# A change to a kernel

A Trainium2 kernel in Tile. Each change is traced through the code before it is run; then its result is given, and at the end why.

## The inputs

From the reference program:

~~~python
D_MODEL = 2048
BATCH = 1
SEQ = 512
DEPTH = 2
MEM_TOKENS = 256
EPS = 1e-6
ROPE_THETA = 10000.0
Q_BLOCK = 128
MLA_HEADS = D_MODEL // 256
QK_NOPE_DIM = 128
QK_ROPE_DIM = 64
QK_HEAD_DIM = QK_NOPE_DIM + QK_ROPE_DIM
V_HEAD_DIM = 128
Q_LORA_RANK = D_MODEL // 4
KV_LORA_RANK = D_MODEL // 8
MLA_WIDTH = MLA_HEADS * V_HEAD_DIM
CONV_WIDTH = D_MODEL // 4
CONV_K = 3
MEM_HEADS = 4
MEM_HEAD_DIM = D_MODEL // 16
MEM_WIDTH = MEM_HEADS * MEM_HEAD_DIM
MIX_WIDTH = MLA_WIDTH + CONV_WIDTH + MEM_WIDTH
IN_SPLITS = (Q_LORA_RANK, KV_LORA_RANK, QK_ROPE_DIM, CONV_WIDTH, CONV_WIDTH, CONV_WIDTH, MEM_WIDTH, MIX_WIDTH)
IN_COLS = Q_LORA_RANK + KV_LORA_RANK + QK_ROPE_DIM + 3 * CONV_WIDTH + MEM_WIDTH + MIX_WIDTH
kernel_name = "hybrid_mla_shortconv_memory_encoder"
_drawn_inputs = setup_inputs
def setup_inputs(seed: int = 0) -> dict:
    key = jax.random.key(seed)
    ks = jax.random.split(key, 16)
    f32 = jnp.float32
    def w(k, shape, fan_in):
        return jax.random.normal(k, shape, f32) * (fan_in ** -0.5)
    def gain(k, shape):
        return 1.0 + 0.02 * jax.random.normal(k, shape, f32)
    x = jax.random.normal(ks[0], (BATCH, SEQ, D_MODEL), f32)
    mem = jax.random.normal(ks[1], (BATCH, MEM_TOKENS, D_MODEL), f32)
    offset = jax.random.randint(ks[2], (BATCH, 1), 0, 4096, dtype=jnp.int32)
    positions = (offset + jnp.arange(SEQ, dtype=jnp.int32)[None, :]).astype(jnp.int32)
    return {
        "x": x,
        "mem": mem,
        "positions": positions,
        "pre_norm_g": gain(ks[3], (DEPTH, D_MODEL)),
        "w_in": w(ks[4], (DEPTH, D_MODEL, IN_COLS), D_MODEL),
        "q_norm_g": gain(ks[5], (DEPTH, Q_LORA_RANK)),
        "w_uq": w(ks[6], (DEPTH, Q_LORA_RANK, MLA_HEADS * QK_HEAD_DIM), Q_LORA_RANK),
        "kv_norm_g": gain(ks[7], (DEPTH, KV_LORA_RANK)),
        "w_ukv": w(ks[8], (DEPTH, KV_LORA_RANK, MLA_HEADS * (QK_NOPE_DIM + V_HEAD_DIM)), KV_LORA_RANK),
        "conv_w": w(ks[9], (DEPTH, CONV_K, CONV_WIDTH), CONV_K),
        "mem_norm_g": gain(ks[10], (DEPTH, D_MODEL)),
        "w_mk": w(ks[11], (DEPTH, D_MODEL, MEM_WIDTH), D_MODEL),
        "w_mv": w(ks[12], (DEPTH, D_MODEL, MEM_WIDTH), D_MODEL),
        "w_o": w(ks[13], (DEPTH, MIX_WIDTH, D_MODEL), MIX_WIDTH),
        "post_norm_g": gain(ks[14], (DEPTH, D_MODEL)),
    }
def setup_inputs(seed=0):
    import zlib
    import numpy as np
    out = dict(_drawn_inputs(seed))
    spreads = {}
    factors = {'q_norm_g': 8.0, 'kv_norm_g': 8.0, 'mem_norm_g': 8.0}
    for name, (base, spread) in spreads.items():
        noise = np.random.default_rng([zlib.crc32(name.encode()), seed]).standard_normal(out[name].shape)
        drawn = base * np.exp(spread * noise) if base else spread * noise
        out[name] = __import__('jax').numpy.asarray(drawn.astype(out[name].dtype))
    for name, factor in factors.items():
        out[name] = (out[name] * factor).astype(out[name].dtype)
    return out
~~~

## The kernel

This version passes the check below. Parts that the changes do not touch are left out, as marked.

~~~python
import concourse.bass as bass
import concourse.tile as tile
from concourse import mybir
from concourse.masks import make_identity
F32 = mybir.dt.float32
F32R = mybir.dt.float32r
I32 = mybir.dt.int32
AF = mybir.ActivationFunctionType
ALU = mybir.AluOpType
AX = mybir.AxisListType
P = 128
D = 2048
S = 512
KT = D // P
NT = S // P
MT = 256
# ... lines 17 to 34 left out
def inv_two_pi_parts(n, bits=12):
# ... lines 36 to 39 left out
    for _ in range(n):
# ... lines 41 to 45 left out
        parts.append(float(part))
# ... lines 47 to 52 left out
class Unit:
    def __init__(self, key, loads=None, more=None, sums=(), then=(), place=None, alloc=None, gain=None, parts=1):
        self.key = key
        self.loads = loads or {}
        self.more = more
        self.sums, self.then = sums, then
        self.place = place
        self.alloc = alloc
        self.gain = gain
        self.parts = parts
class Program:
# ... lines 64 to 70 left out
    def begin_loads(self, n):
        def f():
            self.early = n
            self.load(n)
# ... lines 75 to 77 left out
    def add(self, fn, units=(), room=0.0, ahead=None):
        self.steps.append((list(units), fn, room, self.ahead if ahead is None else ahead))
    def defer(self, cost, fn):
        self.queue.append((cost, fn))
# ... lines 82 to 87 left out
    def run(self):
# ... lines 89 to 92 left out
        at = {"load": 0, "prep": 0}
        users = {}
        for c, u in enumerate(seq):
            users.setdefault(u.key, []).append(c)
        after = {a: b for cs in users.values() for a, b in zip(cs, cs[1:])}
# ... lines 98 to 107 left out
        def load(upto):
            upto = max(upto, self.early)
            while at["load"] < min(upto, len(seq)):
                u = seq[at["load"]]
                for key, srcs in u.loads.items():
                    t = u.place() if u.place else raw.tile([P, 1024], F32, tag="raw", name=f"wr{len(tiles)}")
                    off = 0
                    for src in srcs:
                        off = move(nc.sync, t, off, src)
                    tiles[key] = t[:, :off]
                at["load"] += 1
# ... lines 119 to 121 left out
        self.load = load
        def prep(upto):
            while at["prep"] < min(upto, len(seq)):
                c = at["prep"]
                load(c + 1)
                while first_more and first_more[0] <= c + self.more_ahead:
                    load(first_more[0] + 1)
# ... lines 129 to 135 left out
                if u.alloc is None:
                    hi = hip.tile([P, 1024], F32R, tag="wh", name=f"wh{c}")
                    lo = lop.tile([P, 1024], F32R, tag="wl", name=f"wl{c}")
                else:
                    hi, lo = u.alloc()
                if u.gain is None:
# ... lines 142 to 145 left out
                else:
                    gains = u.gain()
                    for k, g in enumerate(gains):
                        h = slice(k * (n // len(gains)), (k + 1) * (n // len(gains)))
                        nc.scalar.activation(hi[:, h], src[:, h], AF.Copy, scale=g)
                        nc.vector.scalar_tensor_tensor(lo[:, h], src[:, h], g, hi[:, h].bitcast(F32),
                                                       op0=ALU.mult, op1=ALU.subtract)
# ... lines 153 to 160 left out
        for units, fn, room, ahead in self.steps:
            n = len(units)
            if n:
                load(c + n + self.ahead + self.loads_ahead)
# ... lines 165 to 172 left out
def encoder(tc, x, xt, mem, memt, positions, columns, w_in, q_norm_g, w_uq, kv_norm_g, w_ukv,
# ... lines 174 to 176 left out
    depth = w_in.shape[0]
# ... lines 178 to 188 left out
    dram = pool("dram", space=bass.MemoryType.DRAM)
    pr = Program(nc, raw_p, hi_p, lo_p)
    add = pr.add
    G = {}
# ... lines 193 to 198 left out
    def slab(name, dt=F32):
        return slabs.tile([P, D], dt, tag="slab", name=nm(name))
# ... lines 201 to 212 left out
    def rsqrt_mean(ssq, n, w=1, more=EPS, on=None):
        ms = small(w, "ms")
        (on or nc.gpsimd).tensor_scalar(ms, ssq, 1.0 / n, more, op0=ALU.mult, op1=ALU.add)
# ... lines 216 to 220 left out
    def setup():
# ... lines 222 to 231 left out
        G.update(ident=identr.bitcast(F32), identr=identr, mhalf=mhalf, junk=const.tile([P, 512], mybir.dt.bfloat16, name="junk"))
        n = KT * depth
        cols = const.tile([P, 2 * n + 12 * depth], F32, name="cols")
        nc.scalar.dma_start(cols, columns)
        for l in range(depth):
            G[f"g1_{l}"] = cols[:, l * KT:(l + 1) * KT]
            G[f"gm_{l}"] = cols[:, n + l * KT:n + (l + 1) * KT]
# ... lines 239 to 245 left out
    def tables():
        n = NT * HALF
        v = {}
        def begin():
            v["scr"] = slab("ropescr").rearrange("p (i n) -> p i n", n=n)
# ... lines 251 to 260 left out
        def term(hi, part):
            def g():
# ... lines 263 to 265 left out
                nc.vector.scalar_tensor_tensor(f, a, part, v["ti"], op0=ALU.mult, op1=ALU.subtract)
# ... lines 267 to 291 left out
        pr.defer(1.4, begin)
        for k in range(4, -1, -1):
            for hi in (False, True):
                pr.defer(0.8, term(hi, parts[k]))
        pr.defer(1.6, wave(0.0))
        pr.defer(1.8, wave(0.25))
    LEFT = {"P1": "A11", "P2": "A12", "P3": "S4", "P4": "A22", "P5": "S1", "P6": "S2", "P7": "S3"}
    class Left:
        def __init__(self, by_tokens):
            self.by_tokens = by_tokens
            self.ops = {}
        def split(self, name, p, src):
            t = self.ops[name, p] = slab(f"{name}{p}", F32R)
            c = src.shape[-1]
            split_to(t[:, :1024].rearrange("p (k c) -> p k c", c=c), t[:, 1024:].rearrange("p (k c) -> p k c", c=c), src)
        def there(self, name, kt, tt):
            return (name, tt if self.by_tokens else kt // 4) in self.ops
        def stationary(self, name, kt, tt):
            if self.by_tokens:
                t, o = self.ops[name, tt], kt * P
            else:
                t, o = self.ops[name, kt // 4], (kt % 4) * 256 + tt * P
            return t[:, o:o + P], t[:, 1024 + o:1024 + o + P]
    def combine(left, p, a11, a12, a21, a22):
        def put_off(fn, *args, **kw):
            pr.defer(1.2, lambda: fn(*args, **kw))
        def split(name, src):
            pr.defer(1.2, lambda: left.split(name, p, src))
        put_off(nc.vector.tensor_tensor, a22, a22, a21, op=ALU.subtract)
        split("S1", a22)
        put_off(nc.vector.scalar_tensor_tensor, a22, a22, -1.0, a11, op0=ALU.mult, op1=ALU.subtract)
# ... lines 323 to 327 left out
    def combine_turned(left, x):
        u = slab("sums").rearrange("p (a k c) -> p a k c", a=2, k=4)
# ... lines 330 to 332 left out
        def split(name, p, src):
            pr.defer(1.2, lambda: left.split(name, p, src))
        def negated(name, p, src):
            t = left.ops[name, p] = slab(f"{name}{p}", F32R)
            hi, lo = (t[:, o:o + 1024].rearrange("p (k c) -> p k c", k=4) for o in (0, 1024))
            nc.scalar.activation(hi, src, AF.Copy, scale=-1.0)
            nc.vector.scalar_tensor_tensor(lo, src, -1.0, hi.bitcast(F32), op0=ALU.mult, op1=ALU.subtract)
        def sum_of(o, a, b, op):
            pr.defer(1.2, lambda: nc.vector.tensor_tensor(o, a, b, op=op))
# ... lines 342 to 348 left out
        for p in two:
            pr.defer(1.2, lambda p=p: negated("S2", p, u[:, p]))
# ... lines 351 to 365 left out
    def group(left, key, w, block, slot, passes, final, hold=None, by_two=False, direct=None):
# ... lines 367 to 371 left out
        def place():
            if len(kept) % 2 == 0:
                kept.append(slab("B12"))
                return kept[-1][:, :1024]
            kept.append(None)
            return kept[-2][:, 1024:]
        def unit(q, c):
            def of(name, loads=(), more=None, sums=(), then=(), **kw):
                at = {"B11": (0, 0), "B12": (0, 1), "B21": (1, 0), "B22": (1, 1)}
                k = lambda n: (key, n, c)
                return Unit(k(name), {k(to): [block(*at[n], c)] for to, n in loads}, more and block(*at[more], c),
                            [(k(a), k(b)) for a, b in sums], [(k(a), k(b)) for a, b in then], **kw)
            if q == "P1":
                return of("P1" if apart else "T", [("P1" if apart else "T", "B11")])
            if q == "P2":
                return of("P2", [("P2", "B21")])
            if q == "P4":
                return of("T", more="B21", alloc=hold)
            if late:
                return {"P5": lambda: of("T", [("B12", "B12")], sums=[("T", "B12")], place=place),
                        "P6": lambda: of("T", [("B22", "B22")], sums=[("T", "B22")]),
                        "P3": lambda: of("B22", then=[("B12", "B22")]),
                        "P7": lambda: of("B12")}[q]()
            if passes is STEADY and q == "P5":
                return of("T", [("B12", "B12")], sums=[("T", "B12")])
            return {"P5": lambda: of("T", [("T", "B11")] if apart else [], more="B12"), "P6": lambda: of("T", more="B22"),
                    "P3": lambda: of("B22", [("B22", "B22")]), "P7": lambda: of("B22", more="B12")}[q]()
        plus = lambda o, a, b: nc.vector.tensor_tensor(o, a, b, op=ALU.add)
        def ended(q, tt):
# ... lines 401 to 429 left out
            elif q == "P7":
                if apart:
                    nc.vector.scalar_tensor_tensor(s[1, 1], ps, -1.0, s[1, 1], op0=ALU.mult, op1=ALU.subtract)
                    plus(s[1, 0], s[1, 0], ps)
                else:
                    nc.scalar.copy(s[1, 1], ps)
                    nc.vector.scalar_tensor_tensor(s[1, 1], s[1, 1], -1.0, s[1, 0], op0=ALU.mult, op1=ALU.subtract)
# ... lines 437 to 450 left out
        def products(q, c, tt, ops):
            hi, lo = (a.rearrange("p (j c) -> p j c", j=2) for a in ops)
            pr.until(lambda: left.there(LEFT[q], 2 * c, tt))
# ... lines 454 to 457 left out
        def step(q, c):
            def f(*ops):
                if c == 0:
                    banks_for(q)
                for tt in range(2):
                    products(q, c, tt, ops[0])
                    if c == 3:
                        ended(q, tt)
            return f
        def two(q, c):
            def f(*ops):
                banks_for(q)
                for tt in range(2):
                    for d in range(2):
                        products(q, c + d, tt, ops[d])
            return f
        def whole(q):
            def f(*ops):
                banks_for(q)
                for tt in range(2):
                    for c in range(4):
                        products(q, c, tt, ops[c])
# ... lines 480 to 489 left out
        for k, names in enumerate(passes):
            if names == ["P4"] and hold:
                out.append([(whole("P4"), [unit("P4", c) for c in range(4)], 4.0)])
                continue
            steps = [(step(q, c), [unit(q, c)], room(q, c)) for c in range(4) for q in names]
            if names == ["P7"] and hold:
                steps[1:] = [s + (4,) for s in steps[1:]]
            if by_two and k == 0:
                steps[:2] = [(two(names[0], 0), [unit(names[0], c) for c in range(2)], 0.0, 1)]
            out.append(steps)
        return out
    def turned_load(h, g):
        X = G["X"][h][g] = slab("X").rearrange("p (k c) -> p k c", c=256)
        nc.sync.dma_start(X.rearrange("p k c -> p (k c)"), xt[h, g])
    def row_load(key, src, t):
        def f():
            G[key, t] = slab("rows")
            nc.sync.dma_start(G[key, t], src[t * P:(t + 1) * P, :])
        return f
    def row_squares(key, t, ssq):
        def f():
            rows = G.pop((key, t))
            if t % 2 == 0:
                G[key, "ssq"] = small(NT, "ssq4")
            nc.scalar.activation(rows, rows, AF.Square, accum_out=G[key, "ssq"][:, t % 2:t % 2 + 1])
            if t % 2:
                ms = G.pop((key, "ssq"))[:, :2]
                nc.vector.tensor_scalar(ms, ms, 1.0 / D, EPS, op0=ALU.mult, op1=ALU.add)
                nc.gpsimd.tensor_tensor(ssq, ms, G["mhalf"][:, :2], op=ALU.pow)
        return f
    def factor_row(name, ps, r):
        row = G[name] = scrap("row", 256)
        wide = scrap("wide", 256).rearrange("p (t c) -> p t c", c=P)
        nc.vector.tensor_copy(wide, r.rearrange("p (t o) -> p t o", o=1).broadcast_to([P, 2, P]))
        for t in range(2):
            nc.tensor.transpose(ps[:, t * P:(t + 1) * P], wide[:, t], G["ident"])
        nc.vector.tensor_copy(row, ps[:, :256])
    def turned_gain(h, g, a):
# ... lines 528 to 533 stand in the diff
        nc.vector.tensor_tensor(X, X, r, op=ALU.mult)
    def transpose_rows(l, t, src, quarters=range(4), on=None):
        if quarters[0] == 0:
            G[f"hT{t}"] = slab("hT").rearrange("p (k c) -> p k c", c=P)
        hT = G[f"hT{t}"]
        g = G[f"g1_{l}"].rearrange("p (k o) -> p k o", o=1)
        for q in quarters:
            ps = bank("hps")
            for j in range(4):
                nc.tensor.transpose(ps[:, j * P:(j + 1) * P], src[:, (4 * q + j) * P:(4 * q + j + 1) * P], G["ident"])
            if (on or (nc.vector if t < 2 else nc.scalar)) is nc.vector:
                nc.vector.tensor_tensor(hT[:, 4 * q:4 * q + 4, :], ps.rearrange("p (j c) -> p j c", j=4),
                                        g[:, 4 * q:4 * q + 4, :].broadcast_to([P, 4, P]), op=ALU.mult)
            else:
                for j in range(4):
                    nc.scalar.activation(hT[:, 4 * q + j, :], ps[:, j * P:(j + 1) * P], AF.Copy,
                                         scale=g[:, 4 * q + j, :])
    def left_half(tt, halves=(0, 1)):
        hT = G[f"hT{tt}"]
        for h in halves:
            G["left"].split(("A11", "A12")[h], tt, hT[:, 8 * h:8 * h + 8, :])
    def right_half(tt):
        a, b = G.pop(f"hT{tt}"), G.pop(f"hT{tt + 2}")
        left = G["left"]
        pr.defer(1.2, lambda: left.split("A22", tt, b[:, 8:, :]))
        combine(left, tt, a[:, :8, :], a[:, 8:, :], b[:, :8, :], b[:, 8:, :])
    def projection(l):
        def block(cols, w):
            def f(h, j, c):
                r = h * 1024 + c * 256
                return w_in[l, r:r + 256, cols[j]:cols[j] + w].rearrange("(a p) c -> p a c", p=P)
            return f
        C = {}
        def own(*names):
            def f():
                for n in names:
                    C[n] = slab(n).rearrange("p (t c) -> p t c", t=NT)
# ... lines 571 to 573 left out
        def fin_u(i, j, tt):
# ... lines 575 to 577 left out
            if C[key] == 2:
                nc.vector.tensor_tensor(C["gc"][:, t, :], C["gc"][:, t, :], C["xi"][:, t, :], op=ALU.mult)
        def fin_g(i, j, tt):
# ... lines 581 to 585 left out
            if C[key] == 2:
                nc.vector.tensor_tensor(C["gb"][:, t, :], C["gb"][:, t, :], C["gg"][:, t, :], op=ALU.mult)
        def own_lat():
            two = [slab("lat") for _ in range(2)]
# ... lines 590 to 593 left out
        gs = [
# ... lines 595 to 601 left out
        return C, gs, owns
    def mem_kt(kt, sl=slice(None)):
        return tuple(t.rearrange("p (k c) -> p k c", c=256)[:, kt % 8, sl] for t in G["mT"][kt // 8])
    def mem_steps(l):
        def unit(name, w, kp):
            return Unit((name, l, kp), {(name, l, kp): [w[kp * 256:(kp + 1) * 256, :].rearrange("(a p) c -> p a c", p=P)]},
                        parts=2 if (name, l, kp) == ("mk", 0, 0) else 1)
        def turned(kp):
            def place():
                if kp % 4 == 0:
                    G.setdefault("mT", []).append((slab("mH", F32R), slab("mL", F32R)))
                return tuple(t[:, (kp % 4) * 512:(kp % 4 + 1) * 512] for t in G["mT"][kp // 4])
            return Unit(("mT", l, kp), {("mT", l, kp): [memt[:, 2 * kp:2 * kp + 2, :]]}, alloc=place,
                        gain=lambda: [G[f"gm_{l}"][:, 2 * kp + a:2 * kp + a + 1] for a in range(2)])
        def keys(kp):
            def f(*ops):
                wk = ops[-1]
                if kp == 0:
                    G["mk"] = [bank("mk") for _ in range(4)]
                    G["mv"] = [bank("mv") for _ in range(2)]
                kh, kl = (a.rearrange("p (j c) -> p j c", j=2) for a in wk)
                for j in range(2):
                    for i in range(4):
                        mm3(G["mk"][i][:, :MT], (kh[:, j, i * P:(i + 1) * P], kl[:, j, i * P:(i + 1) * P]),
                            mem_kt(2 * kp + j), kp == 0 and j == 0, kp == 7 and j == 1)
            return f
        def values(kp):
            def f(wv):
                vh, vl = (a.rearrange("p (j c) -> p j c", j=2) for a in wv)
                for t in range(2):
                    for j in range(2):
                        mm3(G["mv"][t], mem_kt(2 * kp + j, slice(t * P, (t + 1) * P)), (vh[:, j, :], vl[:, j, :]),
                            kp == 0 and j == 0, kp == 7 and j == 1)
                if kp == 7:
                    G.pop("mT")
            return f
        return [s for kp in range(8) for s in ((keys(kp), [turned(kp)] * (l == 0) + [unit("mk", w_mk[l], kp)], 0.8),
                                               (values(kp), [unit("mv", w_mv[l], kp)], 0.8))]
    def kept_away(n, l):
        d = G[n + "d"] = dram.tile([P, D], F32, name=f"{n}d{l}")
        nc.gpsimd.dma_start(d, G.pop(n).rearrange("p a b c -> p (a b c)").bitcast(F32))
    def values_out(l):
        vm = G["Vm"] = slab("Vm", F32R).rearrange("p (s t c) -> p s t c", s=2, t=2)
        for t in range(2):
            r = G["rm"][:, t:t + 1]
            nc.scalar.activation(vm[:, 0, t, :], G["mv"][t], AF.Copy, scale=r)
            nc.vector.scalar_tensor_tensor(vm[:, 1, t, :], G["mv"][t], r, vm[:, 0, t, :].bitcast(F32),
                                           op0=ALU.mult, op1=ALU.subtract)
        kept_away("Vm", l)
    def keys_out(l):
        km = G["Km"] = slab("Km", F32R).rearrange("p (s i c) -> p s i c", s=2, i=4)
        for i in range(4):
            ks = scrap("ks", MT)
            nc.vector.tensor_tensor(ks, G["mk"][i][:, :MT], G["rm_row"], op=ALU.mult)
# ... lines 656 to 670 stand in the diff
            nc.gpsimd.dma_start(two[i], G["mTd"][2 * h + i])
        G.setdefault("mT", []).append(two)
    def mem_fetch():
        for n, k in (("Km", 4), ("Vm", 2)):
            t = slab(n, F32R)
            nc.gpsimd.dma_start(t, G[n + "d"])
            G[n] = t.rearrange("p (s i c) -> p s i c", s=2, i=k)
    def turn4(view, j, dst=None):
        ps = bank("tps")
        for t in range(NT):
            nc.tensor.transpose(ps[:, t * P:(t + 1) * P], view(t)[:, j * P:(j + 1) * P], G["ident"])
        return ps
    def y_slab(k):
        if k not in G["ys"]:
            G["ys"][k] = slab("y").rearrange("p (j c) -> p j c", j=4)
        return G["ys"][k]
    def gate_turn(j, view, c):
        def f():
            ps = turn4(view, c)
            nc.scalar.activation(y_slab(j // 4)[:, j % 4, :], ps, AF.Silu)
        return f
    def conv_turn(l, c, C):
        def f():
            u = turn4(lambda t: C["gc"][:, t, :], c)
            y, w = y_slab(2)[:, c, :], G[f"cw{l}"]
            nc.vector.tensor_scalar_mul(y, u, w[:, 1, c:c + 1])
            nc.vector.scalar_tensor_tensor(y[:, 1:], u[:, :S - 1], w[:, 0, c:c + 1], y[:, 1:], op0=ALU.mult, op1=ALU.add)
            nc.vector.scalar_tensor_tensor(y[:, :S - 1], u[:, 1:], w[:, 2, c:c + 1], y[:, :S - 1],
                                           op0=ALU.mult, op1=ALU.add)
            g = turn4(lambda t: C["gb"][:, t, :], c)
            nc.vector.tensor_tensor(y, y, g, op=ALU.mult)
        return f
    def qm_turn(j, C):
        def f():
            if j == 0:
                G["Qm"] = tuple(slab(n, F32R).rearrange("p (i c) -> p i c", i=4) for n in ("QmH", "QmL"))
# ... lines 707 to 709 left out
            nc.vector.scalar_tensor_tensor(lo, ps, SC_MEM, hi.bitcast(F32), op0=ALU.mult, op1=ALU.subtract)
        return f
    def normalise(views, n, gain, by=None):
# ... lines 713 to 717 left out
        if by:
            nc.gpsimd.tensor_scalar(r, r, by, None, op0=ALU.mult)
        def times(t, v):
            return lambda: nc.vector.scalar_tensor_tensor(v, v, r[:, t:t + 1], gain, op0=ALU.mult, op1=ALU.mult)
        for t, v in enumerate(views):
            pr.defer(0.7, times(t, v))
# ... lines 724 to 727 left out
    def latents_begin(l, C):
# ... lines 729 to 732 left out
        pr.defer(0.0, lambda: G.update(normalised=l))
    def k_rope(C):
        m = scrap("kpm").rearrange("p (b t s i) -> p b t s i", b=2, t=NT, s=2)
        m1, m2 = m[:, 0], m[:, 1]
        for t in range(NT):
            kp = C["lat"][t][:, O_PE:O_PE + ROPE].rearrange("p (s i) -> p s i", s=2)
            nc.vector.tensor_tensor(m1[:, t], kp, G["cos2"][:, t], op=ALU.mult)
            for s in range(2):
                nc.vector.tensor_tensor(m2[:, t, s, :], kp[:, 1 - s, :], G["sin2"][:, t, s, :], op=ALU.mult)
# ... lines 742 to 749 left out
    def k_rope_turn():
        kab = slab("KAB", F32R)
# ... lines 752 to 757 left out
    def latent_turn(l, tag, j):
        def f():
            if j == 0:
                pr.until(lambda: G.get("normalised") == l)
                if tag == "cq":
                    G["cq"] = tuple(slab(n, F32R).rearrange("p (k c) -> p k c", c=S) for n in ("cqH", "cqL"))
                else:
                    both = slab("ckv", F32R).rearrange("p (s k c) -> p s k c", s=2, k=2)
# ... lines 766 to 771 left out
    def q_rope_steps(l):
        wl = w_uq[l].rearrange("(a p) (h c) -> p a h c", p=P, c=NOPE + ROPE)
        st = {}
        def unit(kp):
            return Unit(("qr", l, kp), {("qr", l, kp): [wl[:, 2 * kp + a, :, NOPE:] for a in range(2)]})
# ... lines 777 to 788 left out
        def rotate(t, sc):
# ... lines 790 to 793 left out
            for s in range(2):
                nc.vector.tensor_tensor(m1[:, :, s, :], q8[:, :, s, :],
                                        cos[:, s:s + 1, :].broadcast_to([P, HEADS, HALF]), op=ALU.mult)
                nc.vector.tensor_tensor(m2[:, :, s, :], q8[:, :, 1 - s, :],
                                        sin[:, s:s + 1, :].broadcast_to([P, HEADS, HALF]), op=ALU.mult)
            nc.vector.tensor_tensor(m1, m1, m2, op=ALU.add)
            return m1.rearrange("p h s i -> p h (s i)")
        def rot(t):
            def g():
                mr = rotate(t, raw_p.tile([P, 1024], F32, tag="raw", name=nm("rm")))
                qs = st["qs", t] = raw_p.tile([P, 1024], F32R, tag="raw", name=nm("qs")).rearrange(
                    "p (h s i) -> p h s i", h=HEADS, s=2)
                split_to(qs[:, :, 0, :], qs[:, :, 1, :], mr)
            return g
        def turn(t):
            def g():
                if t == 0:
                    G["QR"] = [slab("QR", F32R).rearrange("p (h c) -> p h c", c=S) for _ in range(2)]
# ... lines 812 to 820 left out
        return ([(products(kp), [unit(kp)]) for kp in range(2)], [(rot(t), []) for t in range(NT)],
                [(turn(t), []) for t in range(NT)])
    def qkv_steps(l, pair, st):
        wl = w_uq[l].rearrange("(a p) (h c) -> p a h c", p=P, c=NOPE + ROPE)
        wkv = w_ukv[l].rearrange("(a p) c -> p a c", p=P)
        qk, kk = ("uq", l, pair), ("ukv", l, pair)
        qu = Unit(qk, {qk: [wl[:, :, 2 * pair + i, :NOPE] for i in range(2)]})
        ku = Unit(kk, {kk: [wkv[:, :, pair * 512:(pair + 1) * 512]]})
        def two(name):
            return slab(name, F32R).rearrange("p (s i c) -> p s i c", s=2, i=2)
# ... lines 831 to 842 left out
        def fk(i):
            def g(*ch):
                if ch:
                    st["kw"] = tuple(a.rearrange("p (j c) -> p j c", j=2) for a in ch[0])
# ... lines 847 to 855 left out
        def fv(b):
            def g():
                if b == 0:
                    st["V"] = slab("V", F32R).rearrange("p (s k c) -> p s k c", s=2, k=NT)
# ... lines 860 to 871 left out
    def head_iters(j, rope, src, keys):
        kts = keys // P
        st = {}
        def score(t):
            def g():
# ... lines 877 to 885 left out
                nc.vector.tensor_reduce(nmax, ps, axis=AX.X, op=ALU.max, negate=True)
# ... lines 887 to 894 left out
        def trans(t):
            def g():
                if t % 2 == 0:
                    st["PT"] = slab("PT", F32R).rearrange("p (s k c) -> p s k c", s=2, k=4)
# ... lines 899 to 906 left out
        def av(b):
            def g():
# ... lines 909 to 915 left out
                if b == 1:
                    y = G["ys"][j // 4][:, j % 4, :]
                    nc.vector.tensor_tensor(y, st["o"], y, op=ALU.mult)
# ... lines 919 to 931 left out
            return ((Q[0][:, i], Q[1][:, i], K[:, 0, i], K[:, 1, i]),
                    (lambda k: V[:, 0, k, ds], lambda k: V[:, 1, k, ds]))
        return head_iters(12 + i, None, src, MT)
    def pipeline(its, between, alone):
        n = len(its)
        for k in range(max(n + 6, max(between) + 1)):
            if k < n:
                add(*its[k][0])
            for s in between.get(k, ()):
                add(*s)
            for b in range(n):
                if k == b + 3 - (b % 2 if alone <= b < n - 4 else 0):
                    add(its[b][1])
            if 0 <= k - 5 < n and its[k - 5][2]:
                add(its[k - 5][2])
    def spread(n, steps, start=0.0):
        out = {}
        for k, s in enumerate(steps):
            out.setdefault(int(n * start + k * n * (1 - start) / len(steps)), []).append(s)
        return out
    def mixer(l, C, gates, pair2, tail):
        prods, rot, turn = q_rope_steps(l)
        add(mem_fetch)
        put([(g, []) for g in gates[:4]], prods[:1], [(g, []) for g in gates[4:]], prods[1:])
        sts = [{} for _ in range(4)]
        qkv = qkv_steps(l, 0, sts[0])
        add(*rot[0])
        fill = []
        for t in range(NT):
            fill += [qkv[t]] + ([rot[t + 1]] if t + 1 < NT else []) + [turn[t]]
        its = [it for i in range(4) for it in mem_head(i)]
        m = len(its)
        between = spread(m, fill + qkv[4:])
        for pair in range(4):
            for i in range(2):
                its += mla_head(2 * pair + i, sts[pair])
# ... lines 968 to 973 stand in the diff
    def y_blocks(p):
        ys = G["ys"]
        a, b = ys[p], ys[2 + p]
        return a[:, :, :256], b[:, :, :256], a[:, :, 256:], b[:, :, 256:]
    def out_proj(l):
        last = l == depth - 1
        st = {"n": [0] * NT, "og": {}, "ssq": {}}
        def og(t):
            if t not in st["og"]:
                st["og"][t] = slab("og")
                st["ssq"][t] = small(4, f"ssqo{t}")
            return st["og"][t]
        def gains(g):
            def f():
                for j in range(2):
                    st["g", g, j] = scrap("g2")
                    nc.gpsimd.dma_start(st["g", g, j], post_norm_g[l, (2 * g + j) * 512:(2 * g + j + 1) * 512]
                                        .partition_broadcast(P))
            return f
        def block(g):
            def f(h, j, c):
                r = h * 1024 + c * 256
                k = (2 * g + j) * 512
                return w_o[l, r:r + 256, k:k + 512].rearrange("(a p) c -> p a c", p=P)
            return f
        def slot(g):
            return lambda i, j, tt: og(2 * i + tt)[:, (2 * g + j) * 512:(2 * g + j + 1) * 512]
        def factor(t):
            if last and t == NT - 1:
                st["r", t] = rsqrt_mean(st["ssq"][t][:, 2:3], D, more=st["pre"], on=nc.vector)
            else:
                tot = small(1, "tot2")
                nc.vector.tensor_reduce(tot, st["ssq"][t], axis=AX.X, op=ALU.add)
                st["r", t] = rsqrt_mean(tot, D, on=nc.vector)
        def fin(g):
            def f(i, j, tt, ps=None):
                t, k = 2 * i + tt, 2 * g + j
                cs = slice(k * 512, (k + 1) * 512)
                def scale():
# ... lines 1013 to 1018 left out
                    nc.vector.tensor_tensor(o, src, st["g", g, j], op=ALU.mult)
                    if last and t == NT - 1 and st["n"][t] == 3:
                        sums = st["ssq"][t]
                        pre = st["pre"] = small(1, "pre")
                        nc.vector.tensor_reduce(pre, sums[:, :2], axis=AX.X, op=ALU.add)
                        nc.vector.tensor_tensor(pre, pre, sums[:, 3:], op=ALU.add)
                        nc.vector.tensor_scalar(pre, pre, 1.0 / D, EPS, op0=ALU.mult, op1=ALU.add)
                    if st["n"][t] == 4:
                        residual(l, st, t)
                if ps is None:
                    pr.defer(0.7, scale)
                else:
                    if last and g == 1:
                        pr.until(lambda: st["n"][t] == 3)
                    scale()
            return f
        def fetch(t):
            def f():
                st.setdefault("x", {})[t] = slab("xr")
# ... lines 1038 to 1040 left out
        def hold():
            if hold_n[0] % 2 == 0:
                st["hold"] = slab("T4h", F32R), slab("T4l", F32R)
            k = hold_n[0] % 2
            hold_n[0] += 1
            return tuple(t[:, k * 1024:(k + 1) * 1024] for t in st["hold"])
# ... lines 1047 to 1050 left out
    def residual(l, st, t):
        last = l == depth - 1
        rows = slice(t * P, (t + 1) * P)
        og = st["og"][t]
        def part(c, n=1024):
            cs = slice(c, c + n)
            xt = st["x"][t]
            nc.vector.scalar_tensor_tensor(xt[:, cs], og[:, cs], st["r", t], xt[:, cs], op0=ALU.mult, op1=ALU.add)
# ... lines 1059 to 1062 left out
        def norm():
# ... lines 1064 to 1070 left out
            r = rsqrt_mean(tot, D, on=nc.vector)
# ... lines 1072 to 1075 left out
            pr.defer(0.6, scale)
        pr.defer(1.2, lambda: part(0))
        if last and t == NT - 1:
            pr.defer(0.7, lambda: part(1536, 512))
            pr.defer(0.7, lambda: part(1024, 512))
        else:
            pr.defer(1.2, lambda: part(1024))
        if not last:
            pr.defer(0.0, norm)
# ... lines 1085 to 1088 left out
    def put(*passes):
        for steps in passes:
            for s in steps:
                add(*s)
    def weave(steps, extra, every, n=1):
        out, extra = [], list(extra)
        for k, s in enumerate(steps):
            out.append(s)
# ... lines 1097 to 1099 left out
        return out + extra
    first = ExitStack()
    add(lambda: first.enter_context(tc.manual_schedule(
        engines={mybir.EngineType.DVE, mybir.EngineType.Activation})))
    add(setup)
    G["X"] = [[None, None], [None, None]]
    add(pr.begin_loads(5))
    add(row_load("x", x[0], 0))
    add(pr.begin_loads(8))
    add(row_load("x", x[0], 1))
    add(lambda: warm(37))
    G["src"], G["dst"] = x[0], None
    for l in range(depth):
        G["left"] = L = Left(l > 0)
        C, gs, owns = projection(l)
        def use(L=L):
            G["left"] = L
            G["ys"] = {}
        ms = mem_steps(l)
        if l == 0:
            add(use)
            both = const.tile([P, 6], F32, name="factors")
            rx, rm = both[:, :4], both[:, 4:]
            G["rm"] = rm
            def row_of(h):
                return lambda: factor_row(f"rx{h}", bank("fps"), rx[:, 2 * h:2 * h + 2])
            def left_part(h, g, p):
                return lambda: G["left"].split(("A11", "A12")[g], p, G["X"][h][g][:, 4 * p:4 * p + 4, :])
            def gain(h, g, a):
                return lambda: turned_gain(h, g, a)
            def scaled(h, g, p):
                return lambda: turned_scale(h, g, p)
            def load(h, g):
                return lambda: turned_load(h, g)
            xr = [(row_load("x", x[0], t), row_squares("x", t, rx[:, t - t % 2:t - t % 2 + 2])) for t in range(NT)]
            mr = [(row_load("m", mem[0], t), row_squares("m", t, rm)) for t in range(2)]
# ... lines 1136 to 1143 stand in the diff
                for f in beside.get(n, ()):
                    add(f)
        else:
            put(ms[:1])
            add(use)
            for n in range(8):
                t, h = n // 2, n % 2
                if h == 0:
                    add(lambda t=t: pr.until(lambda: f"hs{t}" in G))
                add(lambda t=t, h=h: transpose_rows(l, t, G[f"hs{t}"], (2 * h, 2 * h + 1)))
                if t < 2:
                    add(lambda t=t, h=h: left_half(t, (h,)))
                elif h:
                    add(lambda t=t: right_half(t - 2))
                put(ms[2 * n + 1:2 * n + 3])
                if n == 0:
                    add(lambda: mem_reload(1))
        (a, b), (a1, b1) = gs[0][:2], gs[1][:2]
        add(owns[0])
# ... lines 1163 to 1194 stand in the diff
                nc.gpsimd.dma_start(G["rm_row"], G["rmd"])
            add(row_back)
            put(a[:1])
            add(lambda: values_out(1))
            put(a[1:2])
            add(lambda: keys_out(1))
            put(a[2:])
        if l == 0:
            add(positions_load)
        else:
            put(b)
        add(owns[1])
        put(a1, b1)
        put(*gs[0][2:])
        if l == 0:
            add(tables)
        put(*gs[1][2:])
        add(owns[2])
        put(gs[2][0])
# ... lines 1214 to 1225 stand in the diff
        put(g4[:2])
        add(lambda l=l, C=C: latents_begin(l, C))
        put(g4[2:8])
        add(lambda C=C: k_rope(C))
        put(g4[8:16])
        lat = [latent_turn(l, "cq", j) for j in range(4)] + [latent_turn(l, "ckv", j) for j in range(2)] + [k_rope_turn]
        gm = lambda t, C=C: C["gm"][:, t, :]
        more = [(f, []) for f in lat + [qm_turn(j, C) for j in range(4)] + [gate_turn(12 + j, gm, j) for j in range(4)]]
        put(weave(g4[16:], more[:12], 2, 2))
        put(more[12:])
        gates = [gate_turn(j, lambda t, C=C, j=j: C["ga0" if j < 4 else "ga1"][:, t, :], j % 4) for j in range(8)]
        G["left"] = Y = Left(False)
        g0, g1, gains, fetch = out_proj(l)
        def low(p):
            return lambda: G["left"].split("A12", p, G["ys"][2 + p][:, :, :256])
        def use_y(Y=Y):
            G["left"] = Y
        def sums(p):
            def f():
                a, b = G["ys"][p], G["ys"][2 + p]
                left = G["left"]
                pr.defer(1.2, lambda: left.split("A11", p, a[:, :, :256]))
                pr.defer(1.2, lambda: left.split("A22", p, b[:, :, 256:]))
                combine(left, p, a[:, :, :256], b[:, :, :256], a[:, :, 256:], b[:, :, 256:])
# ... lines 1250 to 1255 stand in the diff
        put(*g0[1:])
        def route(l=l):
            if l == depth - 1:
                G["src"], G["dst"] = G["dst"], out[0]
            else:
                G["src"], G["dst"] = x[0], dram.tile([S, D], F32, name="xs")
        add(route)
        put(g1[1][:3])
        add(gains(1))
        put(g1[1][3:], g1[2][:3])
        for t in range(3):
            add(fetch(t))
            put(g1[2][3 * t + 3:3 * t + 6])
        if l + 1 < depth:
            add(lambda: mem_reload(0))
        put(g1[3][:1])
        add(fetch(3))
        put(g1[3][1:], g1[4])
        if l + 1 == depth:
            add(pr.settle)
    with tc.manual_schedule(engines={mybir.EngineType.PE, mybir.EngineType.SP, mybir.EngineType.Pool}):
        pr.run()
    es.close()
_INS = ["positions", "w_in", "q_norm_g", "w_uq", "kv_norm_g", "w_ukv", "w_mk", "w_mv", "w_o", "post_norm_g"]
def kernel(**inputs):
    import numpy as np
    import concourse.bacc as bacc
    from concourse.bass_utils import run_bass_kernel_spmd
    nc = bacc.Bacc("TRN2", target_bir_lowering=False, num_devices=1, dynamic_dma_scratch_size=2048)
    x, mem = np.asarray(inputs["x"]), np.asarray(inputs["mem"])
    columns = np.concatenate([np.asarray(inputs[n]).reshape(-1, P) for n in ("pre_norm_g", "mem_norm_g", "conv_w")]).T
    given = {n: np.asarray(inputs[n]) for n in _INS}
    given.update(
        x=x, mem=mem, columns=columns, inv_freq=np.array(INV_FREQ, np.float32),
        xt=x[0].T.reshape(2, 8, P, 2, 256).transpose(3, 0, 2, 1, 4).reshape(2, 2, P, D),
        memt=mem[0].T.reshape(KT, P, MT).transpose(1, 0, 2))
# ... lines 1292 to 1296 left out
    out = nc.dram_tensor("out_0_dram", (1, S, D), F32, kind="ExternalOutput").ap()
# ... lines 1298 to 1301 left out
~~~

## The check

Each version is built for the chip and then run in the instruction-level simulator with its race detector on. The run must end, and the outputs must be finite and agree with the reference within bounds. A version can fail by a data race, a semaphore race, a deadlock, NaN or inf, wrong values, a read of memory that it has not written, or a refusal by the build. The simulator fills memory that was never written with NaN and refuses most reads of bytes that still belong to an earlier tile. Tile gives a tile its slot at its first write; tiles of one tag take their slots in the order in which the code first writes them, while other ready work may be reordered; a deadlock over slots is found when the kernel is built.

## Change 1, to the kernel above

~~~diff
--- before.py
+++ after.py
@@ -528,6 +528,11 @@
         X = G["X"][h][g]
         for k in range(4 * a, 4 * a + 4):
             nc.scalar.activation(X[:, k, :], X[:, k, :], AF.Copy, scale=G["g1_0"][:, 8 * g + k:8 * g + k + 1])
+    def turned_both(h, g, ks):
+        X = G["X"][h][g]
+        for k in ks:
+            nc.vector.scalar_tensor_tensor(X[:, k, :], X[:, k, :], G["g1_0"][:, 8 * g + k:8 * g + k + 1], G[f"rx{h}"],
+                                           op0=ALU.mult, op1=ALU.mult)
     def turned_scale(h, g, p):
         X = G["X"][h][g][:, 4 * p:4 * p + 4, :]
         r = G[f"rx{h}"].rearrange("p (o c) -> p o c", o=1).broadcast_to([P, 4, 256])
@@ -656,15 +661,23 @@
             split_to(km[:, 0, i, :], km[:, 1, i, :], ks)
         kept_away("Km", l)
     def mem_turned_steps(l):
+        st = {}
+        def unit(q):
+            def place():
+                if q % 2 == 0:
+                    st[q // 2] = slab("mHL", F32R)
+                return tuple(st[q // 2][:, o:o + 512] for o in ((q % 2) * 512, 1024 + (q % 2) * 512))
+            return Unit(("mT", l, q), {("mT", l, q): [memt[:, 2 * q:2 * q + 2, :]]}, alloc=place,
+                        gain=lambda: [G[f"gm_{l}"][:, 2 * q + a:2 * q + a + 1] for a in range(2)])
         def step(q):
             def f(ops):
-                for i in range(2):
-                    nc.gpsimd.dma_start(G["mTd"][2 * (q // 2) + i, :, (q % 2) * 1024:(q % 2 + 1) * 1024],
-                                        ops[i].bitcast(F32))
+                if q % 2:
+                    c = (q % 4 - 1) * 512
+                    for i in range(2):
+                        nc.gpsimd.dma_start(G["mTd"][2 * (q // 4) + i, :, c:c + 1024],
+                                            st[q // 2][:, i * 1024:(i + 1) * 1024].bitcast(F32))
             return f
-        return [(step(q), [Unit(("mT", l, q), {("mT", l, q): [memt[:, 4 * q:4 * q + 4, :]]},
-                                gain=lambda q=q: [G[f"gm_{l}"][:, 4 * q + a:4 * q + a + 1] for a in range(4)])])
-                for q in range(4)]
+        return [(step(q), [unit(q)]) for q in range(8)]
     def mem_reload(h):
         two = slab("mH", F32R), slab("mL", F32R)
         for i in range(2):
@@ -968,6 +981,10 @@
             nxt = tail if pair == 3 else spread(6 if pair == 2 else 8, qkv_steps(l, pair + 1, sts[pair + 1]))
             if pair == 2:
                 nxt.update(pair2)
+            if pair < 2 and l + 1 < depth:
+                turned = turned if pair else mem_turned_steps(l + 1)
+                for k in range(4):
+                    nxt.setdefault(2 * k + 1, []).append(turned[4 * pair + k])
             for k, v in nxt.items():
                 between[m + 8 * pair + k] = v
         pipeline(its, between, m)
@@ -1136,8 +1153,8 @@
             beside = {
                 1: [load(0, 0)], 3: [xr[0][1], load(0, 1)], 5: [xr[1][1], mr[0][0]], 6: [mr[1][0]], 7: [gain(0, 0, 0)],
                 8: [gain(0, 0, 1), row_of(0)], 9: [scaled(0, 0, 0)], 10: [left_part(0, 0, 0), gain(0, 1, 0)],
-                11: [scaled(0, 0, 1), gain(0, 1, 1)], 12: [left_part(0, 0, 1)], 13: [scaled(0, 1, 0), mr[0][1], load(1, 0)],
-                14: [left_part(0, 1, 0)], 15: [scaled(0, 1, 1), mr[1][1], load(1, 1)],
+                11: [scaled(0, 0, 1), gain(0, 1, 1)], 12: [left_part(0, 0, 1)], 13: [scaled(0, 1, 0), mr[0][1], xr[2][0]],
+                14: [left_part(0, 1, 0)], 15: [scaled(0, 1, 1), mr[1][1], xr[3][0]],
             }
             for n in range(16):
                 put(ms[n:n + 1])
@@ -1163,32 +1180,29 @@
         if l == 0:
             put(a[:1])
             add(left_part(0, 1, 1))
-            add(xr[2][0])
+            add(load(1, 0))
             put(a[1:2])
+            add(load(1, 1))
+            put(a[2:3])
+            add(lambda: values_out(0))
+            add(xr[2][1])
+            put(a[3:])
             add(lambda: factor_row("rm_row", G["mk"][1][:, MT:], G["rm"]))
-            add(lambda: values_out(0))
             def row_away():
                 G["rmd"] = dram.tile([P, MT], F32, name="rmd")
                 nc.gpsimd.dma_start(G["rmd"], G["rm_row"])
             add(row_away)
-            add(xr[3][0])
-            put(a[2:3])
+            add(xr[3][1])
+            put(b[:1])
             add(lambda: keys_out(0))
-            put(a[3:])
             add(first.close)
-            put(b[:1])
-            add(xr[2][1])
             put(b[1:2])
-            add(xr[3][1])
-            for g in range(2):
-                for k in range(2):
-                    add(lambda g=g, k=k: pr.defer(0.0, gain(1, 1 - g, k)))
-            put(b[2:])
             add(row_of(1))
             for g in (1, 0):
-                for k in range(2):
-                    add(lambda g=g, k=k: pr.defer(1.2, scaled(1, g, k)))
+                for k in range(0, 8, 2):
+                    add(lambda g=g, k=k: pr.defer(1.0, lambda: turned_both(1, g, (k, k + 1))))
             add(lambda: pr.defer(0.0, lambda: combine_turned(G["left"], G["X"])))
+            put(b[2:])
         else:
             def row_back():
                 G["rm_row"] = scrap("row", 256)
@@ -1214,12 +1228,7 @@
         conv = [(conv_turn(l, c, C), []) for c in range(4)]
         put(weave(gs[2][1] + gs[2][2], conv, 2), *gs[2][3:])
         add(owns[3])
-        if l + 1 < depth:
-            add(lambda: G.update(mTd=dram.tile([4, P, D], F32, name="mTd")))
-            turned = mem_turned_steps(l + 1)
-            put(turned[:2], *gs[3], turned[2:])
-        else:
-            put(*gs[3])
+        put(*gs[3])
         add(owns[4])
         add(lambda l=l: latents_rows(l))
         g4 = [s for steps in gs[4] for s in steps]
@@ -1250,6 +1259,8 @@
             return f
         last_pair = {0: [(sums(0), []), g0[0][0]], 1: [g0[0][1]], 2: [g0[0][2]], 3: [g0[0][3]],
                      4: [g1[0][0]], 8: [g1[0][1]], 9: [g1[0][2]], 10: [g1[0][3]]}
+        if l + 1 < depth:
+            add(lambda: G.update(mTd=dram.tile([4, P, D], F32, name="mTd")))
         mixer(l, C, gates, {6: [(use_y, []), (low(0), [])], 7: [(low(1), [])]}, last_pair)
         add(sums(1))
         add(gains(0))
~~~

### Trace

1. The hunks in order.
 - Hunk 1 adds `turned_both(h, g, ks)`: Vector, in place on `X[:, k, :]` ([P, 256] F32), scalar `g1_0` column, second tensor `G[f"rx{h}"]`.
 - Hunk 2 rewrites `mem_turned_steps`: eight units of [P, 512], `alloc` from `slab("mHL", F32R)` (tag "slab"), and a DMA on every odd q to `mTd`.
 - Hunk 3 puts those steps into `between` of the mixer for pairs 0 and 1.
 - Hunk 4 swaps `load(1, 0)`, `load(1, 1)` for `xr[2][0]`, `xr[3][0]` in `beside`.
 - Hunk 5 reorders layer 0's first group: X loads, row squares, `values_out`, `factor_row("rm_row")`, `keys_out`, `first.close`, and the turned products.
 - Hunk 6 removes the old placement around `gs[3]`.
 - Hunk 7 creates `mTd` before `mixer`.

2. Layout of `mTd`. `mem_reload` reads `G["mTd"][2 * h + i]` into slabs `two[i]` of [P, 2048]; `mem_kt(kt)` takes `G["mT"][kt // 8]`, column block `kt % 8` of 256. So row 2h+0 holds hi of kt 8h..8h+7.
 Unit q loads `memt[:, 2q:2q+2, :]`, 512 columns, kt 2q and 2q+1. Its place is hi at (q%2)*512 and lo at 1024+(q%2)*512. At q=1 the slab holds hi kt 0..3 in 0:1024 and lo in 1024:2048.
 The DMA at q=1: c = (1-1)*512 = 0, rows 0 and 1, columns 0:1024. At q=3: c = 1024, rows 0 and 1. At q=5: 5%4-1=0, rows 2 and 3, columns 0:1024. At q=7: c=1024, rows 2 and 3. All four rows are filled in full, and kt 4 lands at column 1024, as `mem_kt` expects.

3. Closures in hunk 2. `gain=lambda` uses `q` of `unit(q)`, a fresh call per q, so the binding is right. `gains` has two entries; `n // 2` is 256 when n is 512, one kt each, `gm` column 2q+a. This matches `turned` of `mem_steps`, whose alloc also returns 512-wide pairs. The even step issues nothing. Both q and q-1 are prepped in sequence before step q runs, since units are prepped in order, so `st[q // 2]` exists and is whole at the odd step.

4. Does the key collide? `("mT", l, q)` with l=1: `mem_steps(1)` adds `turned(kp)` only when `l == 0`. Layer 1 therefore has no other user of `("mT", 1, q)`. Layer 0 uses ("mT", 0, kp). The old version used the same key form.
 The passed `l` is `l + 1` = 1, so `gm_1` from `cols` is read, written in `setup`.

5. Hunk 3 runs for l=0 only (depth 2). Pair 0: `turned if pair else mem_turned_steps(l + 1)` evaluates the call first, so `turned` is bound before pair 1 reads it. Entries k=0..3 go to keys 1, 3, 5, 7. `spread(8, ...)` makes a dict of lists with keys within 0..7, and `setdefault` appends to the list at a key or makes a new one. Pair 2 and 3 are untouched. Does `between[m + 8 * pair + k] = v` overwrite? Keys are m+0..7 and m+8..15, disjoint. Each entry is a `(fn, units)` pair; `add(*s)` accepts it. `turned` was printed nowhere else in the function; `prods, rot, turn` are different names.

6. Slab pressure in hunk 3. Each `mHL` slab is first written at prep of an even unit and released after its DMA at the odd step, two or more iterations later. First writes follow code order in the tag. Does a slot wait close a cycle? Four single slabs live one after the other, in place of raw/hi/lo tiles. In the mixer at the same time live Qm, Km, Vm, QR, cq, ckv, KAB, y slabs, per-pair Q, K, V and PT. The number of "slab" slots is in lines left out, so the total cannot be formed. By data, the DMA that frees a `mHL` slab depends only on the prep's own Activation and Vector writes, and prep happens at most a few units ahead; no consumer of a later slab is needed to free it. A full pool would still need an older slab freed by work that does not itself wait for the new slab's first write; whether the pool fills depends on the slot count. That count is open.

7. `mTd` in hunk 7 is added as a step before `mixer`'s steps. The step functions read `G["mTd"]` at run time, after that step. `mem_reload(0)` runs after `g1[2]`, `mem_reload(1)` in layer 1, both after all eight steps. Tile tracks the DRAM tile, so the DMA reads follow the DMA writes.

8. Hunk 4. `xr[2][0]` is `row_load("x", x[0], 2)` at 13, `xr[3][0]` at 15. `row_squares` pops `G[("x", 2)]` in hunk 5 at `xr[2][1]`, after. `G["x","ssq"]` is created at t=2 (even) and popped at t=3. Between them no other "x" squares run. `rx[:, 2:4]` is written at `xr[3][1]`. `mr` uses a separate key.

9. Hunk 5, X loads. `load(1, 0)` sits after `left_part(0, 1, 1)`, `load(1, 1)` after `a[1:2]`. Readers are `turned_both(1, ...)`, later. Is the name `load` the local one? `def load(h, g)` in the `if l == 0` block, same function; right.
 `xr[2][1]` and `xr[3][1]` come before `row_of(1)`, which reads `rx[:, 2:4]` into `G["rx1"]`.

10. Removed gain. Previously `gain(1, ...)` scaled by `g1_0`, then `turned_scale` by `rx`. `turned_both` multiplies by column `8 * g + k` for k 0..7 and by `rx1`. For g: k pairs (0,1),(2,3),(4,5),(6,7) cover all eight. `turned_gain` also uses `8 * g + k`. X[:, k, :] is [P, 256] and `rx1` is [P, 256] from `scrap("row", 256)`. The lambda binds g and k by default, and the inner lambda reads those. Both SBUF inputs start at partition 0, so the quadrant rule in the Trainium skill (two SBUF inputs) is met. In place with equal access patterns, element by element.

11. Lifetime of `rx1`. It comes from `scrap("row", 256)`, and `rm_row` too, same name "row" with `factor_row`. Order now: `rm_row` made first, then `row_away`, `keys_out` reads it, then `row_of(1)` makes `rx1`. Before, `rm_row` likewise preceded `row_of(1)`. `rx0` is last read at 15's `scaled`. Thus `rm_row` is finished by `keys_out(0)`, emitted before `row_of(1)`; no overlap is new.

12. PSUM of `rm_row`. `factor_row("rm_row", G["mk"][1][:, MT:], ...)` writes columns 256:512 of bank mk[1], still holding keys in 0:256. It now comes after `a[3:]`, and before `keys_out`. `mk` banks stay claimed until `keys_out(0)`, which moved after `b[:1]`; `mv` banks until `values_out`, moved after `a[2:3]`.
 The transposes clear the bank's written-bits, not data; the mk group ended at kp=7, so its data stands.

13. Bank cycle? The banks: mk 4 and mv 2, all 6 of 8 at the end of the memory part. Group `a` takes its own through `banks_for(q)`, two token tiles by two column halves possibly, in left-out lines. Old order: `values_out` was emitted after `a[1:2]`, `keys_out` after `a[2:3]`. Now `values_out` follows `a[2:3]`, `keys_out` follows `b[:1]`. What are a and b? `(a, b) = gs[0][:2]`: passes of steps, `a` at least four steps. If `a` is one pass name P1, its four steps share banks taken at c=0: two tiles, one bank each, filling 8. If `a` interleaves names, step 1 would take two more before `values_out` in both versions. `b[:1]` starts a new pass: `banks_for` needs banks, and by then `values_out` has freed mv's two, and a's own are evacuated. Layer 1 emits `values_out` after `a[:1]` and `keys_out` after `a[1:2]`, so fewer held is usual there. With one name in `a`, demand is 2 (P1) + 2 (P2 in the two mv banks) + 4 mk = 8, with `fps` for `row_of(1)` taken only after `keys_out`. If `a` were `["P1","P2"]` style interleaved, old code after `a[:2]` would have needed 4+6=10 before `values_out`, which could not have passed; so up to `a[1:2]` two banks suffice.

14. Could `a[2:3]` open a new pass? Steps are `for c in range(4) for q in names`: with one name, steps 0..3 are c=0..3, so none does. With `by_two`, `steps[:2]` merge, and `a` has three entries: `a[2:3]` is c=3 and `a[3:]` is empty. Either way only `a`'s banks are used before `values_out`.

15. Deferred left operands. `products` runs `pr.until(lambda: left.there(LEFT[q], 2 * c, tt))`, which drains the queue until the op exists. P1 uses A11, P2 uses A12 or B21's partner; those come from `left_part(0, ...)`, all before. `left_part(0, 1, 1)` is A12 p=1 after `a[:1]`, as before. `combine_turned` is deferred behind the eight `turned_both`, and reads `X` of both halves; the queue is in order. It is now queued before `b[2:]`, earlier in program order than before was (after). Steps of `gs[0][2:]` wait by `until`.
 X[0] slabs stay live until then, as before.

16. `first.close` now stands after `b[:1]` and `keys_out`, later by one step relative to `a[3:]`; it ends the manual order of Vector and Activation. Inside manual order, does an instruction on Vector wait on something emitted later? `xr[2][1]`, `xr[3][1]`, `factor_row` and `keys_out` all depend on earlier emitted work: loads at 13 and 15, transposes emitted in the same call. `factor_row`'s Vector copy waits PE transposes emitted just before it, and PE waits the Vector `wide` copy before that. No reverse edge.
 Prep's hi/lo splits on Activation and Vector wait slots freed by PE products emitted earlier.

17. Slab use in hunks 4 and 5. At 13 and 15 a `rows` slab replaces an X slab each; X loads then come after `a[:1]` and `a[1:2]`, replacing the rows loaded there. Rows 2 and 3 now live until `xr[2][1]`, and all four of {rows2, rows3, X10, X11} overlap for about the same stretch as in the old order, where X10, X11 and rows 2, 3 overlapped until `b[1:2]`. Peak is not above the old one; Vm's and Km's slabs come while the rows are still held, as they did before. `xr[2][1]` now ends before Km is written.

18. Weighing. Index maps, bindings and producer orders close. The riskiest new access is the mixer's `mHL` slab, whose slot count rests on unseen lines; its release needs only its own DMA, emitted at the odd step. PSUM closes by the order of `values_out` before `b[:1]`. Forecast: the version passes, with slot deadlock the remaining risk.

Verdict before the run: it passes the check (chance of passing: 75 in 100).

### Result

The version passed the check. It also gave the right result on a Trainium2 chip.

## Why change 1 passed

A near version read memory that it had not written, or went out of bounds:

~~~text
RuntimeError: Attempt to read data for sbuf tensor mHL_372_4609 (id: 673) accessed memory that's potentially conflicting with
  - Vm_164_3704 (line 200, 
~~~

From that version to this one:

~~~diff
--- before.py
+++ after.py
@@ -666,6 +666,6 @@
             def place():
                 if q % 2 == 0:
-                    st["t"] = slab("mHL", F32R)
-                return tuple(st["t"][:, o:o + 512] for o in ((q % 2) * 512, 1024 + (q % 2) * 512))
+                    st[q // 2] = slab("mHL", F32R)
+                return tuple(st[q // 2][:, o:o + 512] for o in ((q % 2) * 512, 1024 + (q % 2) * 512))
             return Unit(("mT", l, q), {("mT", l, q): [memt[:, 2 * q:2 * q + 2, :]]}, alloc=place,
                         gain=lambda: [G[f"gm_{l}"][:, 2 * q + a:2 * q + a + 1] for a in range(2)])
@@ -676,5 +676,5 @@
                     for i in range(2):
                         nc.gpsimd.dma_start(G["mTd"][2 * (q // 4) + i, :, c:c + 1024],
-                                            st["t"][:, i * 1024:(i + 1) * 1024].bitcast(F32))
+                                            st[q // 2][:, i * 1024:(i + 1) * 1024].bitcast(F32))
             return f
         return [(step(q), [unit(q)]) for q in range(8)]
~~~

The place most easily broken is the handle under which a step finds its slab. `place` runs when a unit is prepared, and `prep(upto)` can prepare units ahead of the step that uses them. `step(q)` looks its slab up only when it runs. The rule comes from this code: a value set at preparation and read in a step must be keyed so that a later preparation cannot replace it.

Here `st[q // 2] = slab("mHL", F32R)` gives each pair of units its own entry. Step 1 therefore reads entry 0, whose four quarters units 0 and 1 filled, even if unit 2 has already put a new slab in entry 1.

The near version kept one `st["t"]`. Preparing an even unit before the preceding odd step pointed that step's DMA at the new slab. The DMA reads 1024 columns from each half, while one even unit fills only 512 of each; the rest still belonged to the earlier tile. This fits the message: a read of an `mHL` tensor conflicting with `Vm`, another `slab("Vm", F32R)` user of the tag. The message is cut off, so which odd q it was is not shown. The two versions differ only in that key. The passing version ran correctly on the chip; no chip run of the near version is given.

The trace in hindsight. The forecast was right. Step 3 decided it with "`st[q // 2]` exists and is whole at the odd step", but never asked whether later preparation could replace the handle; step 18 called the slot count the riskiest point instead. Step 6 is false in "in place of raw/hi/lo tiles": the unit sets `alloc`, not `place`, so `raw.tile` still receives its load. Its "one after the other" is false too: the near run fits a second slab taken before the first one's DMA was issued. Step 17 is false in "Vm's and Km's slabs come while the rows are still held": `xr[3][1]` precedes `put(b[:1])` and `keys_out(0)`, so only Vm does. Its "about the same stretch" is false too: all four slabs now overlap only from `load(1, 1)` after `a[1:2]` to `xr[2][1]` after `a[2:3]`, where in the old order they overlapped from `xr[3][0]` after `a[1:2]` to `xr[2][1]` after `b[:1]`; row 3 lives on until `xr[3][1]`. The result settles the slot doubt of step 6 and the bank doubt of steps 13 and 14, which rested on left-out lines.

To carry over. When a change lets a unit's allocation callback store a tile that a later step looks up, check that preparation running ahead cannot overwrite the entry before that step reads it.
